# Hybrid attention, state-space and MLP layer over sample and prompt tokens

A Trainium2 kernel in Tile, and a series of changes to it. Each change is traced through the code, then its result is given.

The kernel runs one hybrid layer over 32 sample, 16 meta and 1024 prompt tokens, split into nine token tiles. PE multiplies in FP32 and in F32R pairs of a high and a low part, `gemm` summing three products per block in PSUM. `attn_block` scores each prompt query tile against its own and the previous key tile held in the two slots of `kS`. Its softmax folds the sinks in, and the values are summed in `po`. `interleave` then steps the state-space chains `decays` and `ssd` between the output-projection matmuls of `wout_stream`, after which the MLP follows. Tile orders all accesses through its dependency tracking, and each tag's `bufs` bounds how many tiles are live.

## The inputs

The reference program's inputs, by name, type and shape:

~~~text
x_prompt: float32 [1, 1024, 1024]
x_sample: float32 [8, 4, 1024]
cache_k: float32 [1, 8, 128, 2, 64]
cache_v: float32 [1, 8, 128, 2, 64]
state_conv: float32 [1, 8, 3, 1024]
state_ssm: float32 [1, 8, 8, 64, 128]
meta_tokens: float32 [16, 1024]
norm1_g: float32 [1, 1024]
w_in: float32 [1, 1024, 2312]
attn_sinks: float32 [1, 8]
attn_out_g: float32 [1, 512]
conv_w: float32 [1, 4, 1024]
conv_b: float32 [1, 1024]
dt_bias: float32 [1, 8]
a_log: float32 [1, 8]
d_skip: float32 [1, 8]
ssm_out_g: float32 [1, 512]
w_out: float32 [1, 1024, 1024]
norm2_g: float32 [1, 1024]
w_up: float32 [1, 1024, 4096]
w_down: float32 [1, 4096, 1024]
norm_f_g: float32 [1024]
~~~

## The kernel

This version passes the check below. Parts that the changes do not touch are left out, as marked.

~~~python
from contextlib import ExitStack
import numpy as np
import concourse.bass as bass
import concourse.tile as tile
from concourse import mybir
from concourse._compat import with_exitstack
F32 = mybir.dt.float32
F32R = mybir.dt.float32r
AF = mybir.ActivationFunctionType
ALU = mybir.AluOpType
PSUM = bass.MemoryType.PSUM
D = 1024
DFF = 4096
NSAMP, NMETA, SEQ = 32, 16, 1024
T = NSAMP + NMETA + SEQ
T0 = NSAMP + NMETA
NT = 9
EPS = 1e-6
NEG = -1e30
CONVL = 8 * 7 + 3 + NMETA + SEQ
CL = CONVL - 3
TOK = [(0, T0)] + [(T0 + 128 * (i - 1), 128) for i in range(1, NT)]
CHT = [(0, 1, 2), (3, 4, 5), (6, 7, 8)]
CH = [(0, 304), (304, 384), (688, 384)]
TM = NSAMP + SEQ
TOKM = [(0, NSAMP)] + [(NSAMP + 128 * (i - 1), 128) for i in range(1, NT)]
CM = [(0, 288), (288, 384), (672, 384)]
TH, TQ = TM // 2, TM // 4
_MCOLS = ([np.arange(512, 640), np.arange(640, 768)] +
# ... lines 30 to 32 left out
def conv_col(c):
    return 56 + (c - NSAMP)
def _consts():
# ... lines 36 to 39 left out
    at = [0]
    def put(name, a):
        a = np.asarray(a, np.float32)
        full = np.zeros((128, a.shape[1]), np.float32)
        full[:a.shape[0]] = a
        cols[name] = (at[0], at[0] + a.shape[1])
        at[0] += a.shape[1]
        parts.append(full)
    put("ident", np.eye(128))
    put("tri", (p <= f))
    blk = np.zeros((48, 48))
    for b in range(8):
        blk[4 * b:4 * b + 4, 4 * b:4 * b + 4] = 1
    blk[32:, 32:] = 1
    put("tri0", blk * (np.arange(48)[:, None] <= np.arange(48)[None, :]))
    put("blk0", blk)
    put("seqm", np.tile(np.kron(np.eye(8), np.ones((4, 1))), (3, 1)))
    resident = at[0]
    pos = np.zeros(T, np.float32)
# ... lines 59 to 61 left out
    ang = (pos[None, :] * inv[:, None]).astype(np.float32).astype(np.float64)
    cos, sin = np.ones((128, T)), np.zeros((128, T))
    for g in range(2):
        for half in range(2):
            rows = slice(64 * g + 8 * half, 64 * g + 8 * half + 8)
            cos[rows], sin[rows] = np.cos(ang), np.sin(ang) * (1 if half else -1)
    put("cos", cos)
    put("sin", sin)
    attn = at[0]
    cur = np.where(f <= p, 0.0, NEG)
    put("pick", np.concatenate([f <= p, f > p], axis=1))
    put("none", np.zeros((128, 1)))
    m1 = np.full((128, 48), NEG)
    for m in range(16):
        m1[:112 + m, 32 + m] = 0.0
    put("mask1", np.concatenate([m1, cur], axis=1))
    ms = np.full((2, 128, 160), NEG)
    for s in range(2):
        for r in range(128):
            b, t = 4 * s + r // 32, r % 4
            ms[s, r, t + 1:128] = 0.0
            ms[s, r, 128 + 4 * b:128 + 4 * b + t + 1] = 0.0
    put("maskS", ms.transpose(1, 0, 2).reshape(128, 320))
    cols["resident"], cols["rope_"], cols["attn_"] = (0, resident), (attn - 2 * T, attn), (attn, at[0])
    return np.concatenate(parts, axis=1), cols
CONSTS, CCOL = _consts()
_V = [("g1", 8), ("g2", 8), ("ga", 4), ("gs", 4), ("cw", 32), ("cb", 8), ("gf", 8), ("dsk", 4), ("sink", 1), ("hv", 24)]
VCOL = {n: sum(w for _, w in _V[:i]) for i, (n, _) in enumerate(_V)}
NV = sum(w for _, w in _V)
def _pack(x_prompt, x_sample, cache_k, cache_v, state_conv, state_ssm, meta_tokens, norm1_g, w_in, attn_sinks,
# ... lines 92 to 98 left out
    vec = [cols(norm1_g[0]), cols(norm2_g[0]), gd(attn_out_g[0]), cols(ssm_out_g[0]), cols(conv_w[0].reshape(-1)),
           cols(conv_b[0]), cols(norm_f_g), two(d_skip[0]), np.tile(np.repeat(attn_sinks[0], 4), 4)[:, None]]
# ... lines 101 to 121 left out
LASTQ = ((0, 272), (272, 256), (528, 264), (792, 264))
_OUTS = [('y', (128, 8 * TM)), ('kp', (128, 128)), ('vp', (128, 128)), ('cv_', (128, 8, 27)), ('hp', (128, 512)),
# ... lines 124 to 135 left out
def f(ap):
    return ap.bitcast(F32)
@with_exitstack
def body(ctx: ExitStack, tc: tile.TileContext, xT, xm, win, wdt, wo, wu, wd, ck, cv, sc, st, sT, vec, consts,
         y, kp, vp, cv_, hp, ko, kn, vo, vn, hsm):
    nc = tc.nc
    PE, ACT, DVE, POOL, SP = nc.tensor, nc.scalar, nc.vector, nc.gpsimd, nc.sync
    vec_in, sc_in, st_in, sT_in = vec, sc, st, sT
    def pool(name, bufs=1, **kw):
        return tc.tile_pool(name=name, bufs=bufs, reuse_waits="tile", **kw)
    def mm(out, a, b, start, stop, on=False):
        PE.matmul(out, lhsT=a, rhs=b, start=start, stop=stop, skip_group_check=on)
# ... lines 148 to 151 left out
    def raw_tile():
        return wring.tile([128, 8, 128], F32, name="wraw", tag="wraw", bufs=2)
    def gps():
        return psg.tile([128, 512], F32, name="g", tag="g", bufs=3)
    def load_w(src, queue=SP, parts=1, eng=POOL, room=None):
        raw = raw_tile()
        hi, lo = room or (wring.tile([128, 8, 128], F32R, name=t, tag=t, bufs=2) for t in ("whi", "wlo"))
# ... lines 159 to 174 left out
    def load_wout(m, half, eng=POOL):
# ... lines 176 to 178 left out
        hl = wring.tile([128, 2, 4, 128], F32R, name=tag, tag=tag, bufs=2)
# ... lines 180 to 183 left out
        def __init__(self, fns, n=1):
            self.fns, self.got, self.n = list(fns), [], n
        def more(self):
            if self.fns:
                self.got.append(self.fns.pop(0)())
        def next(self):
            while self.fns and len(self.got) <= self.n:
                self.more()
            return self.got.pop(0)
    def gemm(ps, w, act, k0=0):
        halves = isinstance(w[0], list)
        nk = 8 if halves else w[0].shape[1]
        for k in range(nk):
            for n, (a, b) in enumerate(((0, 0), (0, 1), (1, 0))):
                mm(ps, w[a][k // 4][:, k % 4, :] if halves else w[a][:, k, :], act[b][(k0 + k) // 4][:, (k0 + k) % 4, :], k == 0 and n == 0, k == nk - 1 and n == 2)
    def interleave(gemms, chains):
        gemms, chains, slot, live = iter(gemms), sorted(chains, key=lambda x: x[0]), 0, []
        more = True
        while more or live or chains:
            while chains and (chains[0][0] <= slot or not (more or live)):
                live.append(chains.pop(0)[1])
            live = [g for g in live if next(g, 1) is None]
            if more:
                more = next(gemms, 1) is None
            slot += 1
    nres = CCOL["resident"][1]
    cs = persist.tile([128, nres], F32, name="cs")
    where = {}
    def c(name, rows=128):
        a, b = CCOL[name]
        for t, (t0, t1) in where.values():
            if t0 <= a < t1:
                return t[:rows, a - t0:b - t0]
    def const_part(p, name, key):
        a, b = CCOL[key]
        t = cs if p is None else p.tile([128, b - a], F32, name=name)
        where[name] = (t, (a, b))
        return t, consts[:, a:b]
    const_part(None, "cs", "resident")
    ident = c("ident")
    ones = persist.tile([128, 128], F32, name="ones")
# ... lines 225 to 228 left out
    nhalf = persist.tile([128, 4], F32, name="nhalf")
    DVE.memset(nhalf, -0.5)
    vec = persist.tile([128, NV], F32, name="vec")
# ... lines 232 to 235 left out
    warm = persist.tile([128, 1], F32, name="warm")
    ACT.activation(out=warm, in_=nhalf[:, 0:1], func=AF.Exp)
    def rstd_of(out, ssq, n):
        w = out.shape[-1]
        DVE.tensor_scalar(out=out, in0=ssq, scalar1=1.0 / n, scalar2=EPS, op0=ALU.mult, op1=ALU.add)
        POOL.tensor_tensor(out=out, in0=out, in1=nhalf[:out.shape[0], :w], op=ALU.pow)
# ... lines 242 to 244 left out
    def act_tiles(chunks):
        return [[[p.tile([128, 4, w], F32R, name=f"act{q}{n}", tag=f"act{q}{n}") for p in (acta, actm)] for q in "hl"]
                for n, (_, w) in enumerate(chunks)]
    def act_cols(X, i):
        ch = i // 3
        a, w = TOKM[i][0] - CM[ch][0], TOKM[i][1]
        return X[ch][0][1][:, :, a:a + w], X[ch][1][1][:, :, a:a + w]
    att_s, kv_s, xb_s, w2 = (ctx.enter_context(ExitStack()) for _ in range(4))
    att = att_s.enter_context(pool("att", side="right"))
    qT = att.tile([128, 4, T], F32, name="qT")
    kvp = kv_s.enter_context(pool("kvp", side="right"))
    dtr = kvp.tile([128, NT, 8], F32, name="dtr")
    kT = kvp.tile([128, T], F32, name="kT")
    vt = kvp.tile([128, NT, 128], F32, name="vt")
    xp = xb_s.enter_context(pool("xp"))
    xs = xp.tile([128, 4, CL], F32, name="xs")
    rtile = xp.tile([128, 4 * CL], F32, name="ropes", tag="bc")
    ropes = rtile[:, 0:2 * T]
    zd = dram.tile([128, 4, T], F32, name="zd")
    dt = xp.tile([128, NT, 8], F32, name="dt")
    te = xp.tile([128, NT, 8], F32, name="te")
    ex = xp.tile([128, NT, 8], F32, name="ex")
    Ac = xp.tile([128, NT, 8], F32, name="Ac")
    ad = dram.tile([NT * 8, 128], F32, name="ad")
    ed = dram.tile([NT * 8, 128], F32, name="ed")
    X = act_tiles(CH)
    pa = w2.enter_context(pool("pa"))
    pps = w2.enter_context(pool("pps", space=PSUM))
    HALF = [slice(0, 64), slice(64, 128)]
    def ps_tile(tag):
        return pps.tile([128, 512], F32, name=tag, tag=tag, bufs=1 if tag == "o" else 2)
    def rms_bcast(wk, eng, bank, sq, rows, n, *tags, late=0):
# ... lines 277 to 282 left out
        rs = wk.tile([128, 1], F32, name="rsb", tag="rsb", bufs=2)
        rstd_of(rs[:rows], ps[:rows, 256:257], n)
        dg = wk.tile([128, 128], F32, name="dg", tag="dg", bufs=2)
# ... lines 286 to 291 left out
    rb1 = pa.tile([128, T], F32, name="rb1")
    rs1 = pa.tile([128, NT], F32, name="rs1")
# ... lines 294 to 296 left out
    SUMS = [(0, 1, 2, 3), (4, 5, 6, 1), (2, 3, 0, 5)]
    XSLOT = [("p", 2, 1028), ("cb", 2, CONVL), ("p", 2, 1028), ("cb", 2, CONVL)]
    def fetch(ch, q):
        c0, cw = CH[ch]
        tag, bufs, w = XSLOT[q]
        xts[ch, q] = pa.tile([128, w], F32, name=tag, tag=tag, bufs=bufs)[:, 0:2 * cw].rearrange("p (k t) -> p k t", k=2)
        SP.dma_start(out=xts[ch, q], in_=xT[:, 8 * c0 + 2 * q * cw:8 * c0 + 2 * (q + 1) * cw].rearrange("p (k t) -> p k t", k=2))
# ... lines 304 to 322 left out
    def norm_x(ch):
# ... lines 324 to 329 left out
        dg = pa.tile([128, 384], F32, name="dg3", tag="thz", bufs=2).rearrange("p (n t) -> p n t", n=3)
# ... lines 331 to 342 left out
    def scaled(out, ps, c0, cw):
        DVE.tensor_tensor(out=out, in0=ps, in1=rb1[:, c0:c0 + cw], op=ALU.mult)
    SWAP = [(i + 8) % 16 if i < 16 else i for i in range(32)]
    def rotate(dst, ps, c0, cw):
        rot = pa.tile([128, 384], F32, name="rot", tag="thz", bufs=2)[:, :cw]
# ... lines 348 to 352 left out
    dtw = pa.tile([128, 8, 8], F32, name="dtw")
    dth = pa.tile([128, 8, 2, 8], F32R, name="dth")
    dt0 = pa.tile([128, 8, 2, 8], F32R, name="dt0")
    def split_dtw():
        POOL.memset(f(dt0), 0.0)
        ACT.copy(out=dth[:, :, 0], in_=dtw)
        ACT.copy(out=dt0[:, :, 0], in_=dtw)
        DVE.tensor_tensor(out=dth[:, :, 1], in0=dtw, in1=f(dth[:, :, 0]), op=ALU.subtract)
    def dt_raw():
        dT = pa.tile([128, 384], F32, name="dT", tag="thz", bufs=2)
# ... lines 363 to 385 left out
    def fetch_ropes(ch):
        c0, cw = CH[ch]
        two = lambda t: t.rearrange("p (n t) -> p n t", n=2)[:, :, c0:c0 + cw]
        SP.dma_start(out=two(ropes), in_=two(consts[:, a:b]))
    rooms = [[pa.tile([128, 8, 128], F32R, name=t, tag=t, bufs=1) for t in ("Qs", "kS")],
             [[pa.tile([128, 4, 128], F32R, name="pT", tag="pT", bufs=4) for n in range(2)] for _ in "hl"]]
# ... lines 392 to 397 left out
    scT = pa.tile([128, 8, 24], F32, name="scT")
    tail = pa.tile([128, 8, 27], F32, name="tail")
# ... lines 400 to 437 left out
    def projections():
        for ch in range(4):
# ... lines 440 to 443 left out
            if ch:
# ... lines 445 to 447 left out
                vs = pa.tile([128, 384], F32, name="vs", tag="thz", bufs=2)
# ... lines 449 to 495 left out
        for n, tag, src in (("kcT", "Qs", ck), ("vc", "kS", cv)):
            caches.append(pa.tile([128, 8, 128], F32, name=n, tag=tag))
# ... lines 498 to 509 left out
        bc.append(xp.tile([128, 4, CL], F32, name="bc", tag="bc"))
        conving = iter(())
        for m in range(8):
            w = weights.next()
            cb = pa.tile([128, CONVL], F32, name="cb", tag="cb", bufs=2)
# ... lines 515 to 531 left out
        for j in range(4):
            w = weights.next()
            for ch, (c0, cw) in enumerate(CH):
# ... lines 535 to 537 left out
                th = pa.tile([128, 384], F32, name="thz", tag="thz", bufs=2)[:, :cw]
# ... lines 539 to 546 left out
            for _ in conving:
                pass
    def softmax_rows(s_out, W, ps, mask, nsink, nm, sm, scale):
        DVE.tensor_tensor_reduce(out=s_out[:, 0:W], in0=ps, in1=mask, scale=-scale, scalar=nsink, op0=ALU.add, op1=ALU.min,
                                 accum_out=nm)
        ACT.activation(out=s_out[:, 0:W + 1], in_=s_out[:, 0:W + 1], func=AF.Exp, bias=nm, scale=-1.0, accum_out=sm)
    caches = []
    kS = []
    def split_k(i):
        k0, w = TOK[i]
        for g in range(2):
            own, src = HALF[g], kT[HALF[g], k0:k0 + w]
            d = lambda hl, h: kS[0][HALF[h], hl, g, i % 2, :w]
            ACT.copy(out=d(0, g), in_=src)
            ACT.copy(out=d(0, 1 - g), in_=src)
            DVE.tensor_tensor(out=d(1, g), in0=src, in1=f(d(0, g)), op=ALU.subtract)
            DVE.tensor_tensor(out=d(1, 1 - g), in0=src, in1=f(d(0, g)), op=ALU.subtract)
    def attn_block(i):
        q0, rows = TOK[i]
        if i == 1:
            mask, kb, segs = c("mask1"), [(0, 48), (1, 128)], [(0, slice(0, 1), 48), (48, slice(1, 2), 128)]
        else:
            other = c("pick")[:, 128 * (1 - i % 2):128 * (2 - i % 2)].bitcast(mybir.dt.uint32)
            mask, kb, segs = c("none").broadcast_to([128, 128]), [(i - 1, 128)], [(0, slice(0, 2), 128)]
            dV = pa.tile([128, 128], F32, name="dV", tag="dV", bufs=1)
            POOL.tensor_tensor(out=dV, in0=vt[:, i, :], in1=vt[:, i - 1, :], op=ALU.subtract)
        W = sum(w for _, w in kb)
        split_k(i)
        Q = pa.tile([128, 2, 4, 128], F32R, name="Qs", tag="Qs", bufs=1)
        for g in range(2):
            own, oth = HALF[g], HALF[1 - g]
            src = qT[own, :, q0:q0 + rows]
            ACT.copy(out=Q[own, g, :, :rows], in_=src)
# ... lines 580 to 582 left out
        for g in range(2):
            p = pa.tile([128, 4, 257], F32, name="p", tag="p", bufs=2)
            nm = pa.tile([128, 4], F32, name="nm", tag="nm", bufs=3)
            sm = pa.tile([128, 4], F32, name="sm", tag="sm", bufs=3)
            ACT.copy(out=p[:rows, :, W], in_=hv[:rows, 2, 4 * g:4 * g + 4])
            for half in range(2):
                s = pps.tile([128, 512], F32, name="s", tag="s", bufs=2).rearrange("p (r k) -> p r k", r=2)
                for rr in range(2):
                    r = 2 * half + rr
                    for at, sl, w in segs:
                        wd = w * (sl.stop - sl.start)
                        for hl in range(2):
                            mm(s[:rows, rr, at:at + wd], Q[:, g, r, :rows], kS[0][:, hl, g, sl, :w], hl == 0, hl == 1)
                if i > 1:
                    DVE.copy_predicated(out=s[:, :, 0:128], mask=other.unsqueeze(1).broadcast_to([128, 2, 128]), data=s[:, :, 128:256])
                for rr in range(2):
                    r = 2 * half + rr
                    h = 4 * g + r
                    softmax_rows(p[:rows, r, :], W, s[:rows, rr, :W], mask, hv[:rows, 2, h:h + 1],
                                 nm[:rows, r:r + 1], sm[:rows, r:r + 1], 0.125)
            DVE.reciprocal(out=sm[:rows], in_=sm[:rows])
            for r in range(0, 4, 2):
                POOL.tensor_tensor(out=p[:rows, r:r + 2, :W], in0=p[:rows, r:r + 2, :W],
                                   in1=sm[:rows, r:r + 2].unsqueeze(2).broadcast_to([rows, 2, W]), op=ALU.mult)
            ps_.append(p)
            yield
        pT = []
        for g in range(2):
            at = 0
            for n, (vi, kw) in enumerate(kb):
                tp = pps.tile([128, 512], F32, name="pt", tag="pt", bufs=2)
                for r in range(4):
                    PE.transpose(tp[:kw, r * rows:(r + 1) * rows], ps_[g][:rows, r, at:at + kw], ident[:rows, :rows])
                pT.append(pa.tile([128, 512], F32, name="pT", tag="pT", bufs=4))
                if i > 1:
                    four = lambda t: t.rearrange("p (r t) -> p r t", r=4)
                    ACT.copy(out=pT[-1], in_=tp)
                    pT.append(pa.tile([128, 512], F32, name="pT", tag="pT", bufs=4))
                    DVE.tensor_tensor(out=four(pT[-1]), in0=four(tp), in1=c("tri").unsqueeze(1).broadcast_to([128, 4, 128]), op=ALU.mult)
                    continue
                (ACT.copy if n else DVE.tensor_copy)(out=pT[-1][:kw, :4 * rows], in_=tp[:kw, :4 * rows])
                at += kw
            yield
        po = pps.tile([128, 512], F32, name="o", tag="o", bufs=1)
        vals = [(vt[:, vi], kw) for vi, kw in kb] + ([(dV, 128)] if i > 1 else [])
        for n, (v, kw) in enumerate(vals):
            for g in range(2):
                mm(po[HALF[g], :4 * rows], v[:kw, HALF[g]], pT[g * len(vals) + n][:kw, :4 * rows], n == 0, n == len(vals) - 1)
        o = po[:, :4 * rows].rearrange("p (r t) -> p r t", r=4)
        ACT.copy(out=qT[:, :, q0:q0 + rows], in_=o)
        yield from norm_o(i, o)
    START = [0] + [24 + round(3.3 * (i - 1)) for i in range(1, NT)]
    def late_of(i):
        if i == 0 or i == NT - 1:
            return 0
        taken = {START[n] + q for n in range(1, NT) for q in (3, 4)}
        return next(n for n in range(9) if START[i] + 8 + n not in taken)
    def norm_o(i, o_ps=None):
        r0, rows = TOK[i][0], TOKM[i][1]
        o = qT[:, :, r0:r0 + rows]
        sq = pa.tile([128, 4, 128], F32, name="sqo", tag="sqo", bufs=1)
        ACT.activation(out=sq[:, :, :rows], in_=o if o_ps is None else o_ps[:, :, :rows], func=AF.Square)
        ps = yield from rms_bcast(pa, POOL, ps_tile, sq[:, :, :rows], rows, 512, "o", "pt", late=late_of(i))
        DVE.tensor_tensor(out=o, in0=o, in1=ps[:, :rows].unsqueeze(1).broadcast_to([128, 4, rows]), op=ALU.mult)
    def attn_sample():
        kcT, vc = caches
        Q = pa.tile([128, 8, 2, 4, 4], F32, name="Qbd")
        POOL.memset(Q, 0.0)
        for g in range(2):
            gs = HALF[g]
            DVE.tensor_copy(out=Q[gs, :, g, :, :], in_=qT[gs, :, 0:32].rearrange("p r (b t) -> p b r t", t=4))
        yield
        SP.dma_start(out=ko, in_=kcT[:, :, 4:128])
        SP.dma_start(out=vo, in_=vc[4:128])
        po = pps.tile([128, 512], F32, name="o", tag="o", bufs=1)
        for s in range(2):
            ps = pps.tile([128, 512], F32, name="s", tag="s", bufs=2)
            for b4 in range(4):
                b = 4 * s + b4
                mm(ps[32 * b4:32 * b4 + 32, 0:128], Q[:, b].rearrange("p g r t -> p (g r t)"), kcT[:, b, :], True, True)
            mm(ps[:, 128:160], Q[:, 4 * s:4 * s + 4].rearrange("p b g r t -> p (b g r t)"), kT[:, 0:32], True, True)
            p = pa.tile([128, 161], F32, name="pS", tag="pS", bufs=1)
            nm = pa.tile([128, 1], F32, name="nmS", tag="nmS", bufs=2)
            sm = pa.tile([128, 1], F32, name="smS", tag="smS", bufs=2)
            ACT.copy(out=p[:, 160:161], in_=sinkS)
            softmax_rows(p, 160, ps[:, 0:160], c("maskS").rearrange("p (s k) -> p s k", s=2)[:, s, :], sinkS, nm, sm, 0.125)
            DVE.reciprocal(out=sm, in_=sm)
            DVE.tensor_scalar(out=p[:, 0:160], in0=p[:, 0:160], scalar1=sm, scalar2=None, op0=ALU.mult)
            yield
            tp = pps.tile([128, 512], F32, name="pt", tag="pt", bufs=2)
            PE.transpose(tp[:, 0:128], p[:, 0:128], ident)
            PE.transpose(tp[:32, 128:256], p[:, 128:160], ident)
            pT = pa.tile([128, 512], F32, name="pT", tag="pT", bufs=4)
            ACT.copy(out=pT[:, 0:128], in_=tp[:, 0:128])
            ACT.copy(out=pT[:32, 128:256], in_=tp[:32, 128:256])
            yield
            mm(po[:, 128 * s:128 * s + 128], vt[:32, 0, :], pT[:32, 128:256], True, False)
            for b4 in range(4):
                a = 128 * s + 32 * b4
                mm(po[:, a:a + 32], vc[:, 4 * s + b4, :], pT[:, 32 * b4:32 * b4 + 32], False, b4 == 3)
        for g in range(2):
            gs = HALF[g]
            DVE.tensor_copy(out=qT[gs, :, 0:32].rearrange("p r (b t) -> p r b t", t=4),
                            in_=po[gs, 0:256].rearrange("p (b g r t) -> p g r b t", b=8, g=2, r=4)[:, g])
    def steps():
        F9 = NT * 8
        dtx = dtr.rearrange("p i h -> p (i h)")
        sc = pa.tile([128, 384], F32, name="sc", tag="thz", bufs=2)
# ... lines 691 to 704 left out
        av = pa.tile([128, 8], F32, name="av")
        ACT.activation(out=av, in_=hv[:, 1, :], func=AF.Exp)
        dA = pa.tile([128, NT, 8], F32, name="dA")
        DVE.scalar_tensor_tensor(out=dA, in0=dt, scalar=-1.0, in1=av.unsqueeze(1).broadcast_to([128, NT, 8]), op0=ALU.mult, op1=ALU.mult)
        yield
        yield
        pc = pps.tile([128, 512], F32, name="s", tag="s", bufs=2)
        acum = pc[:, 0:F9].rearrange("p (i h) -> p i h", h=8)
        tot = pc[:, 128:128 + F9].rearrange("p (i h) -> p i h", h=8)
        mm(acum[:, 1:NT, :], c("tri"), dA[:, 1:NT, :], True, True)
        mm(tot[:, 1:NT, :], ones, dA[:, 1:NT, :], True, True)
        mm(acum[:48, 0, :], c("tri0", 48), dA[:48, 0, :], True, True)
        mm(tot[:48, 0, :], c("blk0", 48), dA[:48, 0, :], True, True)
        yield
        POOL.memset(Ac[:, 0], 0.0)
        for rows, s in ((128, slice(1, NT)), (48, slice(0, 1))):
            DVE.tensor_copy(out=Ac[:rows, s], in_=acum[:rows, s])
            DVE.tensor_tensor(out=te[:rows, s], in0=tot[:rows, s], in1=Ac[:rows, s], op=ALU.subtract)
            ACT.activation(out=ex[:rows, s], in_=tot[:rows, s], func=AF.Exp)
            ACT.activation(out=te[:rows, s], in_=te[:rows, s], func=AF.Exp)
        yield
        tp = ps_tile("o")
        PE.transpose(tp[:F9, 0:128], Ac.rearrange("p i h -> p (i h)"), ident)
        for n, (dst, func, sign) in enumerate(((ad, AF.Copy, -1.0), (ed, AF.Exp, 1.0))):
            t = pa.tile([F9, 128], F32, name=f"At{n}")
            ACT.activation(out=t, in_=tp[:F9, 0:128], func=func, scale=sign)
            SP.dma_start(out=dst, in_=t)
    def first():
        yield from attn_sample()
        kS.append(pa.tile([128, 2, 2, 2, 128], F32R, name="kS", tag="kS"))
        split_k(0)
        yield
        yield from norm_o(0)
    def step_chain():
        yield from dt_raw()
        yield
        yield from steps()
# ... lines 742 to 768 left out
    hd = dram.tile([128, 8, TM], F32, name="hd")
    he = dram.tile([128, 8, TM], F32, name="he")
    def ptile(tag="s"):
        return ppt.tile([128, 512], F32, name=tag, tag=tag, bufs=3 if tag == "s" else 1)
# ... lines 773 to 777 left out
    DEC = {}
    def decays(i):
        M = TOK[i][1]
        z = "0" if i == 0 else ""
        Ab = sp.tile([128, 8, M], F32, name="Ab", tag="Ab" + z, bufs=1 if i == 0 else 2)
        SP.dma_start(out=Ab[:M], in_=ad[8 * i:8 * i + 8, 0:M].unsqueeze(0).broadcast_to([M, 8, M]))
        eA = sp.tile([128, 4, M], F32, name="eA", tag="eA" + z, bufs=1 if i == 0 else 2)
        for hh in range(2):
            src = ed[8 * i:8 * i + 8, 0:M].rearrange("(j q) t -> q j t", q=2)[hh]
            SP.dma_start(out=eA[HALF[hh]], in_=src.unsqueeze(0).broadcast_to([64, 4, M]))
        DEC[i] = Ab, eA
        yield
    xs0 = sp.tile([128, 4, T0], F32, name="xs0")
    bc0 = sp.tile([128, 4, T0], F32, name="bc0")
# ... lines 792 to 795 left out
    def load_kept(m, ch, wk):
        c0, cw = CM[ch]
        hb = wk.tile([128, 384], F32, name="hb", tag="hb", bufs=4)[:, :cw]
        SP.dma_start(out=hb, in_=hd[:, m, c0:c0 + cw])
        return hb
    def mixer_half(m, ch, w, hb, wk, eng, tag="s2"):
        c0, cw = CM[ch]
        ps = gps()
        gemm(ps[:, :cw], w, X[ch], 4)
        DVE.tensor_tensor(out=hb, in0=hb, in1=ps[:, :cw], op=ALU.add)
        if m == 0:
            ACT.activation(out=sq[ch], in_=hb, func=AF.Square)
        else:
            s2 = wk.tile([128, 384], F32, name="s2", tag=tag, bufs=1 if tag == "s2" else 4)
            ACT.activation(out=s2[:, :cw], in_=hb, func=AF.Square)
            eng.tensor_tensor(out=sq[ch], in0=sq[ch], in1=s2[:, :cw], op=ALU.add)
    def gained(m, out, x):
        ACT.activation(out=out, in_=x, func=AF.Copy, scale=vec[:, V_G2 + m:V_G2 + m + 1])
    xn = {}
    def wout_stream():
        ws, hbs = {}, []
        order = [(0, 0), (0, 1), (1, 0), (1, 1), (0, 2), (1, 2)] + [(m, ch) for m in range(2, 8) for ch in range(3)]
        def load_x(m, ch):
            c0, cw = CM[ch]
            hb = sp.tile([128, 384], F32, name="hb", tag="hb", bufs=4)[:, :cw]
            SP.dma_start(out=hb, in_=xm[:, 8 * c0 + m * cw:8 * c0 + (m + 1) * cw])
            hbs.append(hb)
        load_x(*order[0])
        load_x(*order[1])
        yield
        for n, (m, ch) in enumerate(order):
            c0, cw = CM[ch]
            if m not in ws:
                ws[m] = weights.next()
            if n + 2 < len(order):
                load_x(*order[n + 2])
            hb = hbs.pop(0)
            ps = gps()
            gemm(ps[:, :cw], ws[m], X[ch])
            DVE.tensor_tensor(out=hb, in0=hb, in1=ps[:, :cw], op=ALU.add)
            SP.dma_start(out=hd[:, m, c0:c0 + cw], in_=hb)
            yield
        acta_s.close()
        opb = act_s.enter_context(pool("opb", side="right"))
        ha = xn["ha"] = opb.tile([128, 8, TM], F32, name="ha")
        c2 = CM[2][0]
        first = [load_kept(0, ch, sp) for ch in range(2)]
        SP.dma_start(out=ha[:, 1], in_=hd[:, 1])
        SP.dma_start(out=ha[:, 2], in_=hd[:, 2])
        SP.dma_start(out=ha[:, 0, c2:], in_=hd[:, 0, c2:])
        for m in range(3, 8):
            SP.dma_start(out=ha[:, m], in_=hd[:, m])
        sq01 = opb.tile([128, CM[2][0]], F32, name="sq01")
        sq.update({ch: sq01[:, CM[ch][0]:CM[ch + 1][0]] for ch in range(2)})
        pieces = [(m, ch) for m in range(8) for ch in range(2)]
        weights.n = 3
        for m, ch in pieces:
            c0, cw = CM[ch]
            if ch == 0:
                w = weights.next()
            hb = ha[:, m, c0:c0 + cw] if m else first[ch]
            mixer_half(m, ch, w, hb, sp, DVE if m > 2 else POOL)
            if m == 0:
                SP.dma_start(out=he[:, m, c0:c0 + cw], in_=hb)
                gained(m, ha[:, m, c0:c0 + cw], hb)
            elif ch == 0 and m > 1:
                SP.dma_start(out=he[:, m - 1, 0:c2], in_=ha[:, m - 1, 0:c2])
            elif ch == 1 and m > 3:
                gained(m - 3, ha[:, m - 3, 0:c2], ha[:, m - 3, 0:c2])
            yield
        SP.dma_start(out=he[:, 7, 0:c2], in_=ha[:, 7, 0:c2])
        for m in (5, 6, 7):
            gained(m, ha[:, m, 0:c2], ha[:, m, 0:c2])
    def xcols(i):
        if i == 0:
            return xs0, bc0[:, 0:2], bc0[:, 2:4]
        a = conv_col(TOK[i][0])
        return xs[:, :, a:a + 128], bc[:, 0:2, a:a + 128], bc[:, 2:4, a:a + 128]
    hs = {}
    first_tile = []
    def ssd(i):
        r0, M = TOK[i]
        X_, B_, C_ = xcols(i)
# ... lines 879 to 888 left out
        for j in range(4):
            ACT.activation(out=X_[:, j, :], in_=X_[:, j, :], func=AF.Copy, scale=dsk[:, j:j + 1])
        xd = sp.tile([128, 8, 64], F32, name="xd", tag="xd", bufs=2)
        xw = sp.tile([128, 8, 64], F32, name="xw", tag="xw" + z, bufs=nb)
        Bt = sp.tile([128, 2, 128], F32, name="Bt", tag="Bt" + z, bufs=nb)
        Gm = sp.tile([128, 2, 128], F32, name="Gm", tag="Gm", bufs=2)
        DVE.tensor_tensor(out=xd[:M], in0=px[:M].rearrange("p (h d) -> p h d", h=8),
                          in1=dt[:M, i, :].unsqueeze(2).broadcast_to([M, 8, 64]), op=ALU.mult)
        POOL.tensor_tensor(out=xw[:M], in0=xd[:M], in1=te[:M, i, :].unsqueeze(2).broadcast_to([M, 8, 64]), op=ALU.mult)
        ACT.copy(out=Bt[:M], in_=pb[:M, 0:256].rearrange("p (g n) -> p g n", g=2))
        tri = c("tri") if i else c("tri0", 48)
        DVE.tensor_tensor(out=Gm[:M, :, :M], in0=pb[:M, 256:256 + 2 * M].rearrange("p (g n) -> p g n", g=2),
                          in1=tri.unsqueeze(1).broadcast_to([M, 2, M]), op=ALU.mult)
        yield
        Mt = sp.tile([128, 2, 4, 128], F32, name="Mt", tag="Mt", bufs=2)
        mt = Mt[:M, :, :, :M]
        for h in range(8):
            e, a = Mt[:M, h // 4, h % 4, :M], Ac[:M, i, h:h + 1]
            ACT.activation(out=e, in_=Ab[:M, h], func=AF.Relu, bias=a)
        ACT.activation(out=mt, in_=mt, func=AF.Exp, scale=-1.0)
        DVE.tensor_tensor(out=mt, in0=mt, in1=Gm[:M, :, :M].unsqueeze(2).broadcast_to([M, 2, 4, M]), op=ALU.mult)
# ... lines 910 to 912 left out
        for j in range(4):
            for hh in range(2):
                h = 2 * j + hh
                mm(py[64 * hh:64 * hh + 64, j, :M], xd[:M, h, :], Mt[:M, h // 4, h % 4, :M], True, True)
        ps = ptile()
        hn = sp.tile([128, 512], F32, name="hn", tag="hn", bufs=2)
        k0 = 32 if i == 0 else 0
        if i:
            POOL.tensor_tensor(out=hn.rearrange("p (h d) -> p h d", h=8), in0=hs[i - 1].rearrange("p (h d) -> p h d", h=8),
                               in1=ex[:, i, :].unsqueeze(2).broadcast_to([128, 8, 64]), op=ALU.mult)
        for g in range(2):
            mm(ps[:, 256 * g:256 * g + 256], Bt[k0:M, g, :], xw[k0:M, 4 * g:4 * g + 4, :], True, True)
# ... lines 925 to 937 left out
        else:
            xS = sp.tile([96, 8, 64], F32R, name="xS")
            BS = sp.tile([96, 2, 128], F32R, name="BS")
# ... lines 941 to 953 left out
    def load_state(j):
        st = sp.tile([128, 8, 128], F32, name="st", tag="st", bufs=2)
        SP.dma_start(out=st, in_=st_in[j])
        sT = sp.tile([128, 8, 128], F32, name="sT", tag="sT", bufs=1)
        SP.dma_start(out=sT, in_=sT_in[j])
        states[j] = st, sT
    def sample_state(j, xw, Bt, eA):
        g = j // 2
        C_ = bc0[:, 2:4]
        if j % 2 == 0:
            Bm[0] = sp.tile([96, 8, 128], F32R, name="Bm", tag="Bm", bufs=1)
# ... lines 965 to 974 left out
        yo = sp.tile([128, 512], F32, name="yo", tag="xw0", bufs=1)[:, 0:256]
# ... lines 976 to 982 left out
        t1 = sp.tile([128, 32], F32, name="t1s", tag="t1s", bufs=1)
# ... lines 984 to 988 left out
        e8 = sp.tile([128, 512], F32, name="e8", tag="xw0", bufs=1)[:, 0:8]
# ... lines 990 to 998 left out
    def gate(i):
        r0, rows = TOK[i][0], TOKM[i][1]
        y = xcols(i)[0][:, :, :rows]
        zt = sp.tile([128, 4, 128], F32, name="zt", tag="zt", bufs=2)
        SP.dma_start(out=zt[:, :, :rows], in_=zd[:, :, r0:r0 + rows])
        DVE.scalar_tensor_tensor(out=y, in0=y, scalar=0.5, in1=zt[:, :, :rows], op0=ALU.mult, op1=ALU.mult)
        sq = sp.tile([128, 4, 128], F32, name="sqy", tag="sqy", bufs=1)
        ACT.activation(out=sq[:, :, :rows], in_=y, func=AF.Square)
        yield
        ps = yield from rms_bcast(sp, DVE, ptile, sq[:, :, :rows], rows, 512)
        for j in range(4):
            DVE.scalar_tensor_tensor(out=y[:, j], in0=y[:, j], scalar=vec[:, V_GS + j:V_GS + j + 1], in1=ps[:, :rows],
# ... lines 1011 to 1014 left out
    def at_slot(i):
        return 1 + (12 if i == 5 else round(2.25 * i))
    interleave(wout_stream(), [(max(1, at_slot(i) - 2), decays(i)) for i in range(NT)] +
               [(at_slot(i), ssd(i)) for i in range(NT)])
    SP.dma_start(out=hp, in_=hs[8])
    w3.close()
# ... lines 1021 to 1026 left out
    sq[2] = nw.tile([128, CM[2][1]], F32, name="sq2")
    rb = pu.tile([128, TM], F32, name="rb")
    OP = {}
    def operand(p, name):
        OP[name] = [p.tile([128, 4, TH], F32R, name=f"x{name}{q}", tag=f"x{name}{q}") for q in "hl"]
        return OP[name]
    def bank(tag):
        return pp5.tile([128, 512], F32, name=tag, tag=tag, bufs=3 if tag == "b" else 2) if tag != "g" else gps()
    def split_op(name, src):
        hi, lo = OP[name]
        for n in (slice(0, 2), slice(2, 4)):
            ACT.copy(out=hi[:, n], in_=src[:, n])
            DVE.tensor_tensor(out=lo[:, n], in0=src[:, n], in1=f(hi[:, n]), op=ALU.subtract)
    def token_norm(acc, w, wk, tag, slow=False):
# ... lines 1041 to 1045 left out
        rs = wk.tile([128, 3], F32, name="rs3", tag="rs3", bufs=2)
        dg = wk.tile([128, 3, 128], F32, name="dg3", tag="dg3", bufs=1)
# ... lines 1048 to 1057 left out
    def row_norm(ch):
        c0, cw = CM[ch]
        ps = yield from token_norm(sq[ch], cw, nw, "c", True)
        ACT.copy(out=rb[:, c0:c0 + cw], in_=ps[:, :cw])
    norms2 = [row_norm(ch) for ch in range(3)]
    NPRE = 6
    u7 = [dram.tile([128, 7, TH], F32, name=f"u7_{p}") for p in range(16)]
    s1d = [dram.tile([128, 2, TQ], F32, name=f"s1d_{p}") for p in range(NPRE)]
    W7 = [0]
    def ring7(p, extra):
        tag = ("whi", "wlo", extra)[W7[0] % 3]
        W7[0] += 1
        return (p if tag == extra else wring).tile([128, 2, 4, 128], F32R, name=tag, tag=tag, bufs=2)
    def split_w(p, extra, src):
        w = ring7(p, extra)
        ACT.copy(out=w[:, 0], in_=src)
        DVE.tensor_tensor(out=w[:, 1], in0=src, in1=f(w[:, 0]), op=ALU.subtract)
        return w
# ... lines 1076 to 1080 left out
    def load_up(upto):
        while loaded[0] < min(upto, len(groups)):
# ... lines 1083 to 1085 left out
            for n in ns:
                own = n or g < 2
                r = (pu if own else wring).tile([128, 8, 128], F32, name=f"wraw{n}", tag="wraw2" if own else "wraw", bufs=2)
                SP.dma_start(out=r, in_=wu[p + 16 * n])
                raws[g, n] = r
    def prep_up(p, j, first):
# ... lines 1092 to 1100 left out
        if j == 5:
            S_[p] = pu.tile([128, 4, 128], F32, name="S", tag="S", bufs=1)
# ... lines 1103 to 1105 left out
        elif j == 7:
            S3 = pu.tile([128, 4, 128], F32, name="S3", tag="S3", bufs=1)
# ... lines 1108 to 1112 left out
    OPN = {1: "b11", 2: "b21", 3: "b22", 4: "t4", 5: "t1", 6: "t2", 7: "t3"}
# ... lines 1114 to 1119 left out
    def copies(tag, ps, bufs=1):
        s = pu.tile([128, 2, TQ], F32, name=tag, tag=tag, bufs=bufs)
        for c in range(2):
            ACT.copy(out=s[:, c], in_=ps[c][:, :TQ])
        return s
    def sums(out, ps, s):
        for c in range(2):
            DVE.tensor_tensor(out=out[:, c], in0=ps[c][:, :TQ], in1=s[:, c], op=ALU.add)
    def relu2(x, half):
        DVE.scalar_tensor_tensor(out=x, in0=x, scalar=0.0, in1=rb[:, TH * half:TH * half + TH], op0=ALU.max, op1=ALU.mult)
        ACT.activation(out=x, in_=x, func=AF.Square)
    def relu2_of(out, ps):
        for c in range(2):
            DVE.scalar_tensor_tensor(out=out[:, c], in0=ps[c][:, :TQ], scalar=0.0, in1=rb[:, two(c)], op0=ALU.max, op1=ALU.mult)
        ACT.activation(out=out, in_=out, func=AF.Square)
    quad = lambda p, q: us[p][:, q].rearrange("p (c t) -> p c t", c=2)
    def run_up(p, j):
# ... lines 1137 to 1142 left out
        elif pre and j == 2:
            product(chain[p, "a"], p, 2, False)
            b = pu.tile([128, 2, TQ], F32, name="b11", tag="s3" if p % 2 else "s2", bufs=1)
            relu2_of(b, chain[p, "a"])
            POOL.dma_start(out=u7[p][:, 4], in_=b.rearrange("p c t -> p (c t)"))
        elif j == 5:
            us[p] = pu.tile([128, 4, TH], F32, name="u", tag="u", bufs=2)
            if pre:
                s_[p, 1] = pu.tile([128, 2, TQ], F32, name="s1", tag="s1", bufs=2)
# ... lines 1152 to 1176 left out
        else:
# ... lines 1178 to 1180 left out
            u, t = us[p], pu.tile([128, 4, TH], F32, name="t", tag="x", bufs=2)
# ... lines 1182 to 1192 left out
    LOOK = 4
# ... lines 1194 to 1200 left out
    ORDER = (1, 6, 7, 4, 5, 3, 2)
    SLOT = {5: 0, 6: 1, 7: 2, 4: 3, 1: 4, 2: 5, 3: 6}
    down = [(j, k) for j in ORDER[:-1] for k in range(16)]
    EARLY = 4
    early, Rv = {}, {}
    def flat(a):
        return a.rearrange("p m q -> p (m q)")
    def load_first(ks):
        raw = raw_tile()
        for n, k in enumerate(ks):
            SP.dma_start(out=raw[:, 4 * n:4 * n + 4], in_=wd[k, :, 0])
            Rv[k] = raw[:, 4 * n:4 * n + 4]
    def acts_first():
        early["a"] = xa.tile([128, 4, TH], F32, name="x1", tag="xb11h")
        for k in range(EARLY):
            SP.dma_start(out=early["a"][:, k], in_=u7[k][:, SLOT[1]])
    def split_first(k):
        if k % 2 == 0:
            early["t"] = xb.tile([128, 4, TH], F32R, name="t1", tag="xt3l" if k else "xt3h")
# ... lines 1220 to 1224 left out
    INTO = {5: (1, 1), 3: (0, 1), 1: (0, 0), 6: (0, 1), 7: (1, 1), 4: (1, 0), 2: (0, 0)}
    BANKS = "ccgggbbb"
# ... lines 1227 to 1243 left out
    for n, name in enumerate(("b12", "b22")):
        xn[name] = pu.tile([128, 4, TH], F32, name=name, tag="x", bufs=2)
        xn[name[:2] + "1"] = pu.tile([128, 4, TH], F32, name=name[:2] + "1", tag="u", bufs=2)
# ... lines 1247 to 1323 left out
    def wtile():
        return dn.tile([128, 4, 128], F32, name="wdr", tag="wdr", bufs=10)
    first = wtile()
    Sv = {k: srp.tile([128, 4, 128], F32, name=f"Sd{k}") for k in range(15, -1, -1)}
    Rv.update({k: srp.tile([128, 4, 128], F32, name=f"Rd{k}") for k in range(15, EARLY - 1, -1)})
    h = hpool.tile([128, 8, TM], F32, name="h")
    got, ready = {}, {}
    AHEAD = (6, 7, 9, 10, 11, 13, 14, 15)
    def block(k, mh, kh):
        r = wtile()
        SP.dma_start(out=r, in_=wd[k + 16 * kh, :, mh])
        return r
    def fetch_down(i):
# ... lines 1337 to 1345 left out
        x = dn.tile([128, TH], F32, name="tr", tag="tr", bufs=5)
        SP.dma_start(out=x, in_=u7[k][:, SLOT[j]])
        got[i] = ws, x
    def prep_down(i):
# ... lines 1350 to 1368 left out
        t = dn.tile([128, 2, TH], F32R, name="ts", tag="ts", bufs=3)
# ... lines 1370 to 1377 left out
    LW = max(w for _, w in LASTQ)
    def squared(c, n):
        hc = h[:, n:n + 4, part_(c)]
        q2 = hpool.tile([128, 4, LW], F32, name="q2", tag="q2", bufs=2)[:, :, :width(c)]
# ... lines 1382 to 1388 left out
        else:
            sums2[c] = hpool.tile([128, width(c)], F32, name=f"ac{c}")
# ... lines 1391 to 1396 left out
    def gained(c, m):
        hm = h[:, m, part_(c)]
        ACT.activation(out=hm, in_=hm, func=AF.Copy, scale=vec[:, V_GF + m:V_GF + m + 1])
# ... lines 1400 to 1404 left out
    def diag(rs, q):
        dg = hpool.tile([128, 128], F32, name="dg1", tag=f"dg{q}", bufs=2)
        DVE.tensor_scalar(out=dg, in0=ident, scalar1=rs[:, q:q + 1], scalar2=None, op0=ALU.mult)
        return dg
# ... lines 1409 to 1413 left out
    def store(q, c, m, n):
        a, w = LASTQ[c]
        q.dma_start(out=y[:, 8 * a + m * w:8 * a + (m + n) * w].rearrange("p (m t) -> p m t", m=n), in_=h[:, m:m + n, part_(c)])
    def normed(c, ps, m, n, eng=DVE):
        w = width(c)
        hm = h[:, m:m + n, part_(c)]
        eng.tensor_tensor(out=hm, in0=hm, in1=ps[:, :w].unsqueeze(1).broadcast_to([128, n, w]), op=ALU.mult)
    def final(c, tag, waits):
# ... lines 1422 to 1426 left out
        rs = hpool.tile([128, 3], F32, name="rs3", tag="rs3", bufs=2)
# ... lines 1428 to 1441 left out
    NE = 4
    w2, raw2, rawt, tq = {}, {}, {}, {}
    def split_last(p, k, x):
        w2[k] = p.tile([128, 2, 4, 128], F32R, name=f"w2_{k}")
        ACT.copy(out=w2[k][:, 0], in_=x)
        DVE.tensor_tensor(out=w2[k][:, 1], in0=x, in1=f(w2[k][:, 0]), op=ALU.subtract)
    def split_acts(t, x):
        ACT.copy(out=t[:, 0], in_=x)
        DVE.tensor_tensor(out=t[:, 1], in0=x, in1=f(t[:, 0]), op=ALU.subtract)
    pre2 = {5: [x for c in (0, 1) for x in [squared(c, 4)]], 3: [x for c in (2, 3) for x in [squared(c, 4)]]}
    fetched = done = EARLY
    for i, (j, k) in enumerate(down):
# ... lines 1454 to 1467 left out
        if j == 3 and 4 <= k < 4 + NE:
            raw2[k - 4] = block(k - 4, 0, 1)
            rawt[k - 4] = dn.tile([128, TH], F32, name="tr", tag="tr", bufs=5)
            SP.dma_start(out=rawt[k - 4][:, 0:width(0)], in_=u7[k - 4][:, SLOT[2], part_(0)])
        if j == 3 and 6 <= k < 6 + 2 * NE:
            n, x = (k - 6) // 2, (k - 6) % 2
            if x:
                tq[n] = w2e.tile([128, 2, width(0)], F32R, name=f"te{n}")
# ... lines 1476 to 1482 left out
    kept2 = [w2p.tile([128, 2, width(1)], F32R, name=f"tk{k}") for k in range(16)]
    def final_last():
        hc, w = h[:, :, part_(1)], width(1)
        nt = len(starts(1))
        q2 = hpool.tile([128, 4, LW], F32, name="q2", tag="q2", bufs=2)[:, :, :w]
# ... lines 1488 to 1497 left out
        part = hpool.tile([128, 3], F32, name="rp3")
# ... lines 1499 to 1504 left out
        rs = hpool.tile([128, 3], F32, name="rs3", tag="rs3", bufs=2)[:, 0:nt]
# ... lines 1506 to 1510 left out
        kept = hpool.tile([128, LW], F32, name="fk")
# ... lines 1512 to 1520 left out
    def prep_last(k):
        x = w2p.tile([128, 4, 128], F32, name="wdq", tag="wdq", bufs=4)
        SP.dma_start(out=x, in_=wd[k + 16, :, 0])
        split_last(w2p, k, x)
    def acts_last(c, k):
        x = w2p.tile([128, LW], F32, name="trq", tag="trq", bufs=4)[:, :width(c)]
        SP.dma_start(out=x, in_=u7[k][:, SLOT[2], part_(c)])
        t = kept2[k] if c else w2p.tile([128, 2, width(0)], F32R, name="tsq", tag="tsq", bufs=4)
# ... lines 1529 to 1565 left out
def kernel(**inputs):
# ... lines 1567 to 1570 left out
    for name, a in _pack(**inputs).items():
        arrays[f"in_{name}"] = a
        args[name] = nc.dram_tensor(f"in_{name}", a.shape, mybir.dt.from_np(a.dtype), kind="ExternalInput").ap()
    for name, shape in _OUTS:
        args[name] = nc.dram_tensor(f"out_{name}", shape, F32, kind="ExternalOutput").ap()
# ... lines 1576 to 1580 left out
~~~

## The check

Each version is built for the chip and then run in the instruction-level simulator with its race detector on. The run must end, and the outputs must be finite and agree with the reference within bounds. A version can fail by a data race (a PSUM bank conflict among them), a semaphore race, a deadlock, NaN or inf, wrong values, a read of memory that it has not written, or a refusal by the build. The simulator fills memory that was never written with NaN and refuses most reads of bytes that still belong to an earlier tile. Tile gives a tile its slot at its first write; tiles of one tag take their slots in the order in which the code first writes them, while other ready work may be reordered; a deadlock over slots is found when the kernel is built.

## Change 1, to the kernel above

~~~diff
--- before.py
+++ after.py
@@ -68,9 +68,8 @@
     put("cos", cos)
     put("sin", sin)
     attn = at[0]
-    cur = np.where(f <= p, 0.0, NEG)
-    put("pick", np.concatenate([f <= p, f > p], axis=1))
-    put("none", np.zeros((128, 1)))
+    prev, cur = np.where(f > p, 0.0, NEG), np.where(f <= p, 0.0, NEG)
+    put("mask", np.concatenate([prev, cur, prev], axis=1))
     m1 = np.full((128, 48), NEG)
     for m in range(16):
         m1[:112 + m, 32 + m] = 0.0
@@ -566,10 +565,9 @@
         if i == 1:
             mask, kb, segs = c("mask1"), [(0, 48), (1, 128)], [(0, slice(0, 1), 48), (48, slice(1, 2), 128)]
         else:
-            other = c("pick")[:, 128 * (1 - i % 2):128 * (2 - i % 2)].bitcast(mybir.dt.uint32)
-            mask, kb, segs = c("none").broadcast_to([128, 128]), [(i - 1, 128)], [(0, slice(0, 2), 128)]
-            dV = pa.tile([128, 128], F32, name="dV", tag="dV", bufs=1)
-            POOL.tensor_tensor(out=dV, in0=vt[:, i, :], in1=vt[:, i - 1, :], op=ALU.subtract)
+            order = [i, i - 1] if i % 2 == 0 else [i - 1, i]
+            a = 128 if i % 2 == 0 else 0
+            mask, kb, segs = c("mask")[:, a:a + 256], [(t, 128) for t in order], [(0, slice(0, 2), 128)]
         W = sum(w for _, w in kb)
         split_k(i)
         Q = pa.tile([128, 2, 4, 128], F32R, name="Qs", tag="Qs", bufs=1)
@@ -593,8 +591,6 @@
                         wd = w * (sl.stop - sl.start)
                         for hl in range(2):
                             mm(s[:rows, rr, at:at + wd], Q[:, g, r, :rows], kS[0][:, hl, g, sl, :w], hl == 0, hl == 1)
-                if i > 1:
-                    DVE.copy_predicated(out=s[:, :, 0:128], mask=other.unsqueeze(1).broadcast_to([128, 2, 128]), data=s[:, :, 128:256])
                 for rr in range(2):
                     r = 2 * half + rr
                     h = 4 * g + r
@@ -614,20 +610,13 @@
                 for r in range(4):
                     PE.transpose(tp[:kw, r * rows:(r + 1) * rows], ps_[g][:rows, r, at:at + kw], ident[:rows, :rows])
                 pT.append(pa.tile([128, 512], F32, name="pT", tag="pT", bufs=4))
-                if i > 1:
-                    four = lambda t: t.rearrange("p (r t) -> p r t", r=4)
-                    ACT.copy(out=pT[-1], in_=tp)
-                    pT.append(pa.tile([128, 512], F32, name="pT", tag="pT", bufs=4))
-                    DVE.tensor_tensor(out=four(pT[-1]), in0=four(tp), in1=c("tri").unsqueeze(1).broadcast_to([128, 4, 128]), op=ALU.mult)
-                    continue
                 (ACT.copy if n else DVE.tensor_copy)(out=pT[-1][:kw, :4 * rows], in_=tp[:kw, :4 * rows])
                 at += kw
             yield
         po = pps.tile([128, 512], F32, name="o", tag="o", bufs=1)
-        vals = [(vt[:, vi], kw) for vi, kw in kb] + ([(dV, 128)] if i > 1 else [])
-        for n, (v, kw) in enumerate(vals):
+        for n, (vi, kw) in enumerate(kb):
             for g in range(2):
-                mm(po[HALF[g], :4 * rows], v[:kw, HALF[g]], pT[g * len(vals) + n][:kw, :4 * rows], n == 0, n == len(vals) - 1)
+                mm(po[HALF[g], :4 * rows], vt[:kw, vi, HALF[g]], pT[g * len(kb) + n][:kw, :4 * rows], n == 0, n == len(kb) - 1)
         o = po[:, :4 * rows].rearrange("p (r t) -> p r t", r=4)
         ACT.copy(out=qT[:, :, q0:q0 + rows], in_=o)
         yield from norm_o(i, o)
@@ -795,7 +784,7 @@
         POOL.tensor_copy(out=a[:, :, 32:48], in_=b[:, :, 56:72])
     def load_kept(m, ch, wk):
         c0, cw = CM[ch]
-        hb = wk.tile([128, 384], F32, name="hb", tag="hb", bufs=4)[:, :cw]
+        hb = wk.tile([128, 384], F32, name="hb", tag="hb", bufs=3)[:, :cw]
         SP.dma_start(out=hb, in_=hd[:, m, c0:c0 + cw])
         return hb
     def mixer_half(m, ch, w, hb, wk, eng, tag="s2"):
@@ -813,23 +802,13 @@
         ACT.activation(out=out, in_=x, func=AF.Copy, scale=vec[:, V_G2 + m:V_G2 + m + 1])
     xn = {}
     def wout_stream():
-        ws, hbs = {}, []
-        order = [(0, 0), (0, 1), (1, 0), (1, 1), (0, 2), (1, 2)] + [(m, ch) for m in range(2, 8) for ch in range(3)]
-        def load_x(m, ch):
-            c0, cw = CM[ch]
-            hb = sp.tile([128, 384], F32, name="hb", tag="hb", bufs=4)[:, :cw]
-            SP.dma_start(out=hb, in_=xm[:, 8 * c0 + m * cw:8 * c0 + (m + 1) * cw])
-            hbs.append(hb)
-        load_x(*order[0])
-        load_x(*order[1])
-        yield
-        for n, (m, ch) in enumerate(order):
+        ws = {}
+        for m, ch in [(0, 0), (0, 1), (1, 0), (1, 1), (0, 2), (1, 2)] + [(m, ch) for m in range(2, 8) for ch in range(3)]:
             c0, cw = CM[ch]
             if m not in ws:
                 ws[m] = weights.next()
-            if n + 2 < len(order):
-                load_x(*order[n + 2])
-            hb = hbs.pop(0)
+            hb = sp.tile([128, 384], F32, name="hb", tag="hb", bufs=3)[:, :cw]
+            SP.dma_start(out=hb, in_=xm[:, 8 * c0 + m * cw:8 * c0 + (m + 1) * cw])
             ps = gps()
             gemm(ps[:, :cw], ws[m], X[ch])
             DVE.tensor_tensor(out=hb, in0=hb, in1=ps[:, :cw], op=ALU.add)
@@ -904,7 +883,10 @@
         mt = Mt[:M, :, :, :M]
         for h in range(8):
             e, a = Mt[:M, h // 4, h % 4, :M], Ac[:M, i, h:h + 1]
-            ACT.activation(out=e, in_=Ab[:M, h], func=AF.Relu, bias=a)
+            if h < 4:
+                DVE.tensor_scalar(out=e, in0=Ab[:M, h], scalar1=a, scalar2=0.0, op0=ALU.add, op1=ALU.max)
+            else:
+                ACT.activation(out=e, in_=Ab[:M, h], func=AF.Relu, bias=a)
         ACT.activation(out=mt, in_=mt, func=AF.Exp, scale=-1.0)
         DVE.tensor_tensor(out=mt, in0=mt, in1=Gm[:M, :, :M].unsqueeze(2).broadcast_to([M, 2, 4, M]), op=ALU.mult)
         yield
@@ -1013,8 +995,8 @@
         ACT.copy(out=hi, in_=y)
         POOL.tensor_tensor(out=lo, in0=y, in1=f(hi), op=ALU.subtract)
     def at_slot(i):
-        return 1 + (12 if i == 5 else round(2.25 * i))
-    interleave(wout_stream(), [(max(1, at_slot(i) - 2), decays(i)) for i in range(NT)] +
+        return 12 if i == 5 else round(2.25 * i)
+    interleave(wout_stream(), [(max(0, at_slot(i) - 2), decays(i)) for i in range(NT)] +
                [(at_slot(i), ssd(i)) for i in range(NT)])
     SP.dma_start(out=hp, in_=hs[8])
     w3.close()
~~~

The change computes each later attention block over both key tiles under a `mask` constant, drops the prefetch in `wout_stream`, gives `hb` three slots, moves four heads' decay to DVE and starts the chains one slot earlier. Two things are to be checked: whether the `order` of key tiles matches the slots of `kS` and the columns of `mask`, and whether three `hb` slots suffice for all tiles live together.

`split_k(i)` writes key tile i into slot `i % 2` of `kS[0]`, and the seg `(0, slice(0, 2), 128)` lays slot 0 in score columns 0–127 and slot 1 in 128–255. For even i these are tiles i and i − 1, which is `[i, i - 1]`, and `a = 128` selects cur, prev. For odd i they are i − 1 and i, and `a = 0` selects prev, cur. Scores, mask and the values taken through `vi` agree. W is 256, the sink fills column 256 of 257, and `g * len(kb) + n` runs 0 to 3 over four `pT` slots.

Each `wout_stream` pass writes one `hb`, adds into it and stores it before its `yield`. The fourth tile's slot therefore waits only on accesses traced earlier. After the loop the two tiles of `first` live together, within three slots, and both `hb` calls ask for 3.

The stream loses its opening `yield` while the chains start one slot earlier, so their relative places stay. The DVE pair add, max with 0.0 is the Relu.

Verdict: it passes the check.

Result: the version passed the check.

## Change 2, on top of change 1

~~~diff
--- before.py
+++ after.py
@@ -263,7 +263,7 @@
     dt = xp.tile([128, NT, 8], F32, name="dt")
     te = xp.tile([128, NT, 8], F32, name="te")
     ex = xp.tile([128, NT, 8], F32, name="ex")
-    Ac = xp.tile([128, NT, 8], F32, name="Ac")
+    nA = xp.tile([128, NT, 8], F32, name="nA")
     ad = dram.tile([NT * 8, 128], F32, name="ad")
     ed = dram.tile([NT * 8, 128], F32, name="ed")
     X = act_tiles(CH)
@@ -705,12 +705,14 @@
         mm(acum[:48, 0, :], c("tri0", 48), dA[:48, 0, :], True, True)
         mm(tot[:48, 0, :], c("blk0", 48), dA[:48, 0, :], True, True)
         yield
+        Ac = pa.tile([128, NT, 8], F32, name="Ac")
         POOL.memset(Ac[:, 0], 0.0)
         for rows, s in ((128, slice(1, NT)), (48, slice(0, 1))):
             DVE.tensor_copy(out=Ac[:rows, s], in_=acum[:rows, s])
             DVE.tensor_tensor(out=te[:rows, s], in0=tot[:rows, s], in1=Ac[:rows, s], op=ALU.subtract)
             ACT.activation(out=ex[:rows, s], in_=tot[:rows, s], func=AF.Exp)
             ACT.activation(out=te[:rows, s], in_=te[:rows, s], func=AF.Exp)
+        DVE.tensor_scalar(out=nA, in0=Ac, scalar1=-1.0, scalar2=None, op0=ALU.mult)
         yield
         tp = ps_tile("o")
         PE.transpose(tp[:F9, 0:128], Ac.rearrange("p i h -> p (i h)"), ident)
@@ -880,15 +882,12 @@
                           in1=tri.unsqueeze(1).broadcast_to([M, 2, M]), op=ALU.mult)
         yield
         Mt = sp.tile([128, 2, 4, 128], F32, name="Mt", tag="Mt", bufs=2)
-        mt = Mt[:M, :, :, :M]
         for h in range(8):
-            e, a = Mt[:M, h // 4, h % 4, :M], Ac[:M, i, h:h + 1]
-            if h < 4:
-                DVE.tensor_scalar(out=e, in0=Ab[:M, h], scalar1=a, scalar2=0.0, op0=ALU.add, op1=ALU.max)
-            else:
-                ACT.activation(out=e, in_=Ab[:M, h], func=AF.Relu, bias=a)
-        ACT.activation(out=mt, in_=mt, func=AF.Exp, scale=-1.0)
-        DVE.tensor_tensor(out=mt, in0=mt, in1=Gm[:M, :, :M].unsqueeze(2).broadcast_to([M, 2, 4, M]), op=ALU.mult)
+            ACT.activation(out=Mt[:M, h // 4, h % 4, :M], in_=Ab[:M, h], func=AF.Exp, bias=nA[:M, i, h:h + 1])
+        for g in range(2):
+            mt = Mt[:M, g, :, :M]
+            DVE.scalar_tensor_tensor(out=mt, in0=mt, scalar=1.0, in1=Gm[:M, g, :M].unsqueeze(1).broadcast_to([M, 4, M]),
+                                     op0=ALU.min, op1=ALU.mult)
         yield
         yield
         py = ptile("y").rearrange("p (j t) -> p j t", j=4)
~~~

The change keeps a negated copy `nA`, moves `Ac` into `pa`, and forms `Mt` by one Exp per head with bias `nA`, clamped at 1 in the multiply by `Gm`. Two things are to be checked: whether all rows of `Ac` are written before `nA` is computed from them, and whether the sign of the rows in `ad`, read as `Ab`, suits the bias `nA`.

`POOL.memset(Ac[:, 0], 0.0)` fills all 128 rows of token tile 0. The loop then copies `acum` into rows 0–127 of tiles 1–8 and rows 0–47 of tile 0. The negation into `nA` is traced after these writes, so every element it reads is written, and `nA` lies in `xp`, outside `pa`.

Let A be the running sum in `Ac`; `dA` is −dt·`av`, so A falls below zero with positive steps. The loop over `ad` still carries `(ad, AF.Copy, -1.0)`, so `Ab` holds −A_t. The version it starts from formed max(A_s − A_t, 0) and took Exp with `scale=-1.0`, a factor of at most 1. Now the exponent is −A_t − A_s = |A_t| + |A_s|, positive on every pair and up to twice the tile's total decay.

The fp32 Exp gives inf beyond 88.7, which a total of 44.4 reaches. ACT writes that into `Mt` before `op0=ALU.min` runs. Where the exponent is smaller, min makes every factor 1, so the decay is also lost. The Exp stands first, so the inf is met first.

Verdict: it produces NaN or inf.

Result: the version produced NaN or inf.

~~~text
NonfiniteError: dt.float32@Ab_3271_set+256:[[1024, 128], [1, 128]]_acted has 8011 nonfinite elements, 48.895263671875%
~~~

## Change 3, to the kernel above

~~~diff
--- before.py
+++ after.py
@@ -904,7 +904,10 @@
         mt = Mt[:M, :, :, :M]
         for h in range(8):
             e, a = Mt[:M, h // 4, h % 4, :M], Ac[:M, i, h:h + 1]
-            ACT.activation(out=e, in_=Ab[:M, h], func=AF.Relu, bias=a)
+            if h < 4:
+                DVE.tensor_scalar(out=e, in0=Ab[:M, h], scalar1=a, scalar2=0.0, op0=ALU.add, op1=ALU.max)
+            else:
+                ACT.activation(out=e, in_=Ab[:M, h], func=AF.Relu, bias=a)
         ACT.activation(out=mt, in_=mt, func=AF.Exp, scale=-1.0)
         DVE.tensor_tensor(out=mt, in0=mt, in1=Gm[:M, :, :M].unsqueeze(2).broadcast_to([M, 2, 4, M]), op=ALU.mult)
         yield
@@ -1013,8 +1016,8 @@
         ACT.copy(out=hi, in_=y)
         POOL.tensor_tensor(out=lo, in0=y, in1=f(hi), op=ALU.subtract)
     def at_slot(i):
-        return 1 + (12 if i == 5 else round(2.25 * i))
-    interleave(wout_stream(), [(max(1, at_slot(i) - 2), decays(i)) for i in range(NT)] +
+        return 12 if i == 5 else round(2.25 * i)
+    interleave(wout_stream(), [(max(0, at_slot(i) - 2), decays(i)) for i in range(NT)] +
                [(at_slot(i), ssd(i)) for i in range(NT)])
     SP.dma_start(out=hp, in_=hs[8])
     w3.close()
~~~

The change computes the decay's Relu for the first four heads on DVE and starts the `decays` and `ssd` chains one slot earlier. Two things are to be checked: whether `DVE.tensor_scalar` with `a` and the ops add and max writes the same values into `Mt` as the Relu, and whether `decays(0)` sets `DEC[0]` before `ssd(0)` uses it when both start in slot 0.

For `h < 4`, `a` is the [M, 1] column `Ac[:M, i, h:h + 1]`, read per partition as the Trainium skill's "VectorE: DVE Perf Modes" describes a scalar operand. `op0` adds it to `Ab[:M, h]` and `op1` takes the maximum with 0.0. The ACT form is Relu of in plus bias with scale 1, the same number, and both engines compute in fp32. The Exp over `mt` reads all eight heads, so Tile orders it behind the four DVE and four ACT writes.

`at_slot(0)` is 0 and `max(0, at_slot(i) - 2)` is 0. The list names `decays` first, the sort on `x[0]` is stable, and `live` is stepped in that order. `decays(0)` sets `DEC[0]` before its only `yield`, so `ssd(0)` follows it.

The `ssd` starts are 0, 2, 4, 7, 9, 12, 14, 16, 18 and the `decays` starts 0, 0, 2, 5, 7, 10, 12, 14, 16. All lie one slot lower, so the two `Ab` slots see the same sequence. The 24 stream passes keep slots 1–24, and the chains gain a slot before `mixer_half`.

Verdict: it passes the check.

Result: the version passed the check.
